# A change to a kernel

A Trainium2 kernel in Tile. Each change is traced through the code before it is run; then its result is given, and at the end why.

## The inputs

From the reference program:

~~~python
D_MODEL = 1024
BATCH = 1
SEQ = 1024
DEPTH = 1
ATT_HEADS = 16
ATT_KV_HEADS = 4
ATT_GROUP = ATT_HEADS // ATT_KV_HEADS
ATT_HEAD_DIM = 64
WINDOW = 128
DN_HEADS = 8
DN_HEAD_DIM = 128
CONV_K = 4
CHUNK = 64
D_FF = 4 * D_MODEL
ATT_Q_W = ATT_HEADS * ATT_HEAD_DIM
ATT_KV_W = ATT_KV_HEADS * ATT_HEAD_DIM
DN_W = DN_HEADS * DN_HEAD_DIM
IN_SPLITS = (ATT_Q_W, ATT_KV_W, ATT_KV_W, DN_W, DN_W, DN_W, DN_W, DN_HEADS, DN_HEADS, D_MODEL, D_MODEL)
D_IN = ATT_Q_W + 2 * ATT_KV_W + 4 * DN_W + 2 * DN_HEADS + 2 * D_MODEL
ALPHA = (2 * DEPTH) ** 0.25
BETA_INIT = (8 * DEPTH) ** -0.25
LN_EPS = 1e-5
RMS_EPS = 1e-6
ADA_SCALE = 0.2
kernel_name = "hybrid_swa_sink_gdn_parallel_deepnorm_adaln"
_drawn_inputs = setup_inputs
def setup_inputs(seed: int = 0) -> dict:
    key = jax.random.key(seed)
    ks = jax.random.split(key, 24)
    nrm = jax.random.normal
    L, D = DEPTH, D_MODEL
    dt = jnp.exp(jax.random.uniform(ks[8], (L, DN_HEADS), minval=np.log(1e-3), maxval=np.log(1e-1)))
    return {
        "x": nrm(ks[0], (BATCH, SEQ, D), jnp.float32),
        "c": nrm(ks[1], (BATCH, D), jnp.float32),
        "w_ada": nrm(ks[2], (L, D, 6 * D), jnp.float32) * (ADA_SCALE * D ** -0.5),
        "b_ada": nrm(ks[3], (L, 6 * D), jnp.float32) * 0.01,
        "w_in": nrm(ks[4], (L, D, D_IN), jnp.float32) * D ** -0.5,
        "conv_w": nrm(ks[5], (L, CONV_K, 3 * DN_W), jnp.float32) * CONV_K ** -0.5,
        "a_log": jnp.log(jax.random.uniform(ks[6], (L, DN_HEADS), minval=1.0, maxval=16.0)),
        "dt_bias": dt + jnp.log(-jnp.expm1(-dt)),
        "sinks": nrm(ks[7], (L, ATT_HEADS), jnp.float32),
        "dn_norm_w": 1.0 + 0.02 * nrm(ks[9], (L, DN_HEAD_DIM), jnp.float32),
        "w_oa": nrm(ks[10], (L, ATT_Q_W, D), jnp.float32) * ATT_Q_W ** -0.5,
        "w_ob": nrm(ks[11], (L, DN_W, D), jnp.float32) * DN_W ** -0.5,
        "w_out": nrm(ks[12], (L, D, D), jnp.float32) * (BETA_INIT * D ** -0.5),
        "ln1_g": 1.0 + 0.02 * nrm(ks[13], (L, D), jnp.float32),
        "ln1_b": 0.02 * nrm(ks[14], (L, D), jnp.float32),
        "w_ff1": nrm(ks[15], (L, D, D_FF), jnp.float32) * D ** -0.5,
        "b_ff1": 0.02 * nrm(ks[16], (L, D_FF), jnp.float32),
        "w_ff2": nrm(ks[17], (L, D_FF, D), jnp.float32) * (BETA_INIT * D_FF ** -0.5),
        "b_ff2": 0.02 * nrm(ks[18], (L, D), jnp.float32),
        "ln2_g": 1.0 + 0.02 * nrm(ks[19], (L, D), jnp.float32),
        "ln2_b": 0.02 * nrm(ks[20], (L, D), jnp.float32),
    }
def setup_inputs(seed=0):
    import zlib
    import numpy as np
    out = dict(_drawn_inputs(seed))
    spreads = {}
    factors = {'b_ada': 4.918,
     'sinks': 200.0,
     'dn_norm_w': 24.949,
     'ln1_b': 2.77,
     'b_ff1': 4.669,
     'b_ff2': 4.067,
     'ln2_g': 22.849,
     'ln2_b': 23.695,
     'w_oa': 4.531,
     'ln1_g': 2.677}
    for name, (base, spread) in spreads.items():
        noise = np.random.default_rng([zlib.crc32(name.encode()), seed]).standard_normal(out[name].shape)
        drawn = base * np.exp(spread * noise) if base else spread * noise
        out[name] = __import__('jax').numpy.asarray(drawn.astype(out[name].dtype))
    for name, factor in factors.items():
        out[name] = (out[name] * factor).astype(out[name].dtype)
    return out
~~~

## The kernel

This version passes the check below. Parts that the changes do not touch are left out, as marked.

~~~python
import heapq
from contextlib import ExitStack
import concourse.bass as bass
import concourse.tile as tile
from concourse import mybir
from concourse._compat import with_exitstack
from concourse.masks import make_identity
F32 = mybir.dt.float32
F32R = mybir.dt.float32r
BF16 = mybir.dt.bfloat16
AF = mybir.ActivationFunctionType
ALU = mybir.AluOpType
# ... lines 13 to 15 left out
P = 128
D = 1024
S = 1024
KT = D // P
NT = S // P
HALF = 512
# ... lines 22 to 29 left out
def hybrid_layer_kernel(ctx: ExitStack, tc: tile.TileContext,
# ... lines 31 to 35 left out
    w_ada, b_ada, w_in, conv_w = w_ada[0], b_ada[0], w_in[0], conv_w[0]
# ... lines 37 to 40 left out
    V, A, G, T = nc.vector, nc.scalar, nc.gpsimd, nc.tensor
    const = ctx.enter_context(tc.tile_pool(name="const", bufs=1))
    wp = ctx.enter_context(tc.tile_pool(name="wp", bufs=4))
    big = ctx.enter_context(tc.tile_pool(name="big", bufs=1))
    ps = ctx.enter_context(tc.tile_pool(name="ps", bufs=2, space=PSUM))
    dram = ctx.enter_context(tc.tile_pool(name="dram", bufs=1, space=DRAM))
    def psum(tag, bufs, name=None):
# ... lines 48 to 52 left out
    attn_d = dram.tile([KT, P, S], F32, name="attn_d")
# ... lines 54 to 56 left out
    og_d = dram.tile([KT, P, S], F32, name="og_d")
    kt_d = dram.tile([8, P, S], F32, name="kt_d")
    kd_d = dram.tile([8, P, S], F32, name="kd_d")
    e_d = dram.tile([8, P, S], F32, name="e_d")
    re_d = dram.tile([8, P, S], F32, name="re_d")
# ... lines 62 to 78 left out
    amask = const.tile([P, 2 * P], F32, name="amask")
# ... lines 80 to 90 left out
    c_col = const.tile([P, KT], F32, name="c_col")
    nc.sync.dma_start(out=c_col, in_=c.rearrange("(k p) -> p k", p=P))
    rows_a = wp.tile([P, P], F32, tag="wl", name="rows_a")
    rows_b = wp.tile([P, P], F32, tag="wl", name="rows_b")
# ... lines 95 to 97 left out
    for src, n in ((b_ada, 48), (ln1_g, KT), (ln1_b, KT), (b_ff1, D_FF // P), (dn_norm_w, 1)):
# ... lines 99 to 103 left out
    for dst, src in ((cols, rows_a), (convc, rows_b)):
        t = psum("a", 2)
        T.transpose(t[:, 0:P], src, ident)
        V.tensor_copy(out=dst, in_=t[:, 0:P])
    bada, g1c, b1c = cols[:, 0:48], cols[:, 48:56], cols[:, 56:64]
    bf1, normw = cols[:, 64:96], cols[:, 96:97]
    convw = convc[:, 0:96].rearrange("p (j k) -> p j k", j=4)
    sinkc = const.tile([P, 16], F32, name="sinkc")
    nc.gpsimd.dma_start(out=sinkc, in_=sinks[None, :].partition_broadcast(P))
    dtb = const.tile([P, 8], F32, name="dtb")
    nc.gpsimd.dma_start(out=dtb, in_=dt_bias[None, :].partition_broadcast(P))
    alog = const.tile([P, 8], F32, name="alog")
    nc.gpsimd.dma_start(out=alog, in_=a_log[None, :].partition_broadcast(P))
    A.activation(out=c_col, in_=c_col, func=AF.Silu)
# ... lines 118 to 134 stand in the diff
    CH, NL = 2, 6
    NF = D_FF // P
# ... lines 137 to 150 stand in the diff
        wseq += [in_cols(w_in, col + h * P) for col in (C_DQ, C_DV, C_Z)]
    wseq += [in_cols(w_oa, f * P) for f in range(KT)] + [in_cols(w_ob, f * P) for f in range(KT)]
    for q in range(4):
        for kh in range(2):
            wseq.append((w_out[kh * 512:(kh + 1) * 512, q * Q:(q + 1) * Q].rearrange("(k p) c -> p k c", p=P),
                         [P, 4, Q], None))
    def ff2_rows(f, spare=None):
        return (w_ff2[f * P:(f + 1) * P, :], [P, D], spare)
    wseq += [in_cols(w_ff1, f * P) for f in range(CH)]
    for i in range(NC):
        n = CH if i < NC - 1 else 4
        wseq += [in_cols(w_ff1, (CH * (i + 1) + f) * P) for f in range(n)]
# ... lines 163 to 175 stand in the diff
        res = []
        for half in range(2):
            sl = slice(half * HALF, (half + 1) * HALF)
            t = mm_tile()
            for k in range(KT):
                T.matmul(t, lhsT=wh[:, k, :], rhs=xh[k][:, sl], start=k == 0, stop=False)
                T.matmul(t, lhsT=wh[:, k, :], rhs=xl[k][:, sl], start=False, stop=False)
                T.matmul(t, lhsT=wl[:, k, :], rhs=xh[k][:, sl], start=False, stop=k == KT - 1)
            res.append(t)
        return res
    halves = [slice(0, HALF), slice(HALF, 2 * HALF)]
    events, count, order = [], [0], [0]
# ... lines 188 to 220 stand in the diff
            t = wp.tile([P, 4, n], F32, tag=tag, name="adaw")
            nc.sync.dma_start(out=t, in_=w_ada[kh * 512:(kh + 1) * 512, lo:lo + n].rearrange("(k p) c -> p k c", p=P))
            ts.append(t)
        m = n // P
        if rows:
# ... lines 226 to 228 left out
            acc = pool.tile([1, n], F32, tag="adarow", name="adarow", bufs=2)
            A.activation(out=acc, in_=t[0:1, 0:n], func=AF.Copy)
        else:
            acc = pool.tile([P, n], F32, tag="adaacc", name="adaacc", bufs=2)
# ... lines 233 to 243 left out
        V.tensor_tensor(out=dst, in0=t[:, 0:m], in1=bada[:, lo // P:lo // P + m], op=ALU.add)
# ... lines 245 to 252 left out
    gp_pool = tc.tile_pool(name="gp", bufs=2, side="right")
    gpool = gp_pool.__enter__()
    vhl_pool = tc.tile_pool(name="vhl", bufs=1, side="right")
# ... lines 256 to 262 left out
    with tc.tile_pool(name="p0", bufs=1, side="right") as p0:
# ... lines 264 to 308 left out
    beta, g, negegc, ekd, last = (small(n) for n in ("beta", "g", "negegc", "ekd", "last"))
    irk, rk, nbrk2, brk, kdc = (small(n) for n in ("irk", "rk", "nbrk2", "brk", "kdc"))
# ... lines 311 to 313 left out
    with tc.tile_pool(name="pa", bufs=2, side="right") as pa:
# ... lines 315 to 376 left out
                re = pa.tile([P, S], F32, tag="re", name="re", bufs=1)
                e = pa.tile([P, S], F32, tag="e", name="e")
                dl = pa.tile([P, NT, P], F32, tag="dl", name="dl", bufs=1)
# ... lines 380 to 396 left out
            pad = pool.tile([P, S + 4], F32, tag="pad", name="pad", bufs=bufs)
# ... lines 398 to 405 left out
        for h in range(8):
            kT = pa.tile([P, S], F32, tag="kT", name="kT")
# ... lines 408 to 410 left out
            junk = pa.tile([P, P], F32, tag="junk", name="junk")
            tps = []
            for half in range(2):
                tp = psum("b", 2)
                for j in range(4):
                    n = 4 * half + j
                    T.transpose(tp[:, j * P:(j + 1) * P], kT[:, n * P:(n + 1) * P], ident)
                    A.activation(out=junk, in_=tp[:, j * P:(j + 1) * P], func=AF.Square,
                                 accum_out=ssk[:, n, h:h + 1])
# ... lines 420 to 426 left out
            kd = pa.tile([P, S], F32, tag="kd", name="kd", bufs=1)
# ... lines 428 to 441 left out
                                           scalar=nbrk2[:, n, h:h + 1], in1=e[:, n * P:(n + 1) * P],
                                           op0=ALU.mult, op1=ALU.mult)
            for b in range(2):
                r = slice(64 * b, 64 * b + 64)
# ... lines 446 to 455 stand in the diff
    pb = pb_pool.__enter__()
    M = so.tile([P, 64, 64], F32, name="M")
    Mf = M.rearrange("p s c -> p (s c)")
# ... lines 459 to 461 left out
    def solve_step(s):
        w = 63 - s
        t = so.tile([P, 1024], F32, tag="st", name="stt", bufs=1)
        tv = t[:, 0:s * w].rearrange("p (a b) -> p a b", a=s)
        V.tensor_tensor(out=tv, in0=bc(M[:, 0:s, s:s + 1], [P, s, w]),
                        in1=bc(M[:, s:s + 1, s + 1:64], [P, s, w]), op=ALU.mult)
        V.tensor_tensor(out=M[:, 0:s, s + 1:64], in0=M[:, 0:s, s + 1:64], in1=tv, op=ALU.add)
    def solve_store():
        nc.gpsimd.dma_start(out=tt_d.rearrange("h b n s c -> (h b n) (s c)"), in_=Mf)
    def solve_store_t(q):
        t = so.tile([P, 16, 64], F32, tag="st", name="tc", bufs=1)
# ... lines 473 to 479 stand in the diff
    for s in range(1, 63):
        at(SOL0 + (SOL1 - SOL0) * acc_c // sum(cost), solve_step, s)
# ... lines 482 to 498 stand in the diff
        hh = pb.tile([P, S], F32R, tag=f"khh{i}", name="khh", bufs=1)
# ... lines 500 to 509 stand in the diff
        qss[j] = qs
        def done(half, pt):
            sl = halves[half]
            for i in range(2):
                r = slice(64 * i, 64 * i + 64)
                o = slice(64 - 64 * i, 128 - 64 * i)
                A.activation(out=qs[i][r, sl], in_=pt[r], func=AF.Copy, scale=0.125)
                V.scalar_tensor_tensor(out=qs[i][o, sl], in0=pt[r], scalar=0.125,
                                       in1=qs[i][r, sl].bitcast(F32), op0=ALU.mult, op1=ALU.subtract)
        return done
    def gate_done(i):
        t = gpool.tile([P, S], F32, tag="gate", name="gate")
        def done(half, pt):
            A.activation(out=t[:, halves[half]], in_=pt, func=AF.Copy)
            if half == 1:
                nc.sync.dma_start(out=(ga_d if i < KT else gb_d)[i % KT], in_=t)
        return done
    att = {}
    def att_scores(s):
        j, n = s // 8, s % 8
        hh, ll = kks[j // 2]
        qs = qss[j]
        lo = max(n - 1, 0) * P
        W = (n + 1) * P - lo
        mo = 2 * P - W
        sc = psum("a", 2)
        sm = pb.tile([P, 2, 2 * P], F32, tag="sm", name="sm")
        st = pb.tile([P, 12], F32, tag="stat", name="stat")
        for i in range(2):
# ... lines 539 to 558 stand in the diff
        tp = psum("b", 2)
        for b in range(nb):
            for i in range(2):
                T.transpose(tp[:, (2 * b + i) * P:(2 * b + i + 1) * P], sm[:, i, b * P:(b + 1) * P], ident)
# ... lines 563 to 569 stand in the diff
        ph, pl_, nb = att.pop(s)
        av = psum("c", 1)
        for b in range(nb):
            vt = vhl[:, max(n - 1, 0) + b, j // 2, :]
# ... lines 574 to 609 stand in the diff
        def done(half, pt):
# ... lines 611 to 620 stand in the diff
        return slice(n * P, (n + 1) * P)
# ... lines 622 to 628 stand in the diff
        dl = nc.gpsimd.dma_start
        for i in range(2):
            r = slice(64 * i, 64 * i + 64)
            dl(out=L21[r], in_=l21_d[h, :, i::2, :])
# ... lines 633 to 645 stand in the diff
        Z = d["Z"] = big4("Z", shape=[P, 4, 64], bufs=1)
        zp = psum("b", 2)
        for n in range(NT):
# ... lines 649 to 655 stand in the diff
        xp = psum("b", 2)
        for n in range(NT):
            r, o = slice(64 * (n % 2), 64 * (n % 2) + 64), slice(64 - 64 * (n % 2), 128 - 64 * (n % 2))
# ... lines 659 to 788 stand in the diff
        heads[h]["vT"] = pce.tile([P, S], F32, tag="vT", name="vT")
# ... lines 790 to 814 stand in the diff
        if sec in (2, 5):
            b = p2.tile([1, HALF], F32, tag="adab", name="adab", bufs=1)
            nc.gpsimd.dma_start(out=b, in_=b_ada[None, lo:lo + HALF])
            T.matmul(t[0:1, :], lhsT=ones[:, 0:1], rhs=acc, start=True, stop=True)
            V.scalar_tensor_tensor(out=b, in0=t[0:1, :], scalar=1.0, in1=b, op0=ALU.add, op1=ALU.add)
            nc.gpsimd.dma_start(out=gt_d[f // 2:f // 2 + 1, halves[half]], in_=b)
        else:
            dst = (sh2 if sec == 3 else sc2)[:, 4 * half:4 * half + 4]
            for j in range(4):
                T.matmul(t[:, j:j + 1], lhsT=acc[:, j * P:(j + 1) * P], rhs=ones[:, 0:1], start=True, stop=True)
            V.tensor_tensor(out=dst, in0=t[:, 0:4], in1=bada[:, lo // P:lo // P + 4], op=ALU.add)
            if sec == 4:
                V.tensor_scalar(out=dst, in0=dst, scalar1=1.0, scalar2=None, op0=ALU.add)
        if f == 7:
            V.tensor_tensor(out=b1c, in0=b1c, in1=sc2, op=ALU.mult)
            V.tensor_tensor(out=sh2, in0=b1c, in1=sh2, op=ALU.add)
            V.tensor_tensor(out=sc2, in0=g1c, in1=sc2, op=ALU.mult)
# ... lines 832 to 866 stand in the diff
    mh, ml = [None] * KT, [None] * KT
# ... lines 868 to 875 stand in the diff
        def done(half, pt):
            sl = halves[half]
            V.tensor_tensor(out=sg[:, sl], in0=pt, in1=sg[:, sl], op=ALU.mult)
            V.tensor_tensor(out=sg[:, sl], in0=sg[:, sl], in1=ta[:, sl], op=ALU.add)
            split(mh[f][:, sl], ml[f][:, sl], sg[:, sl])
# ... lines 881 to 890 stand in the diff
            V.bn_stats(out=st[:, 6 * half:6 * half + 6], in_=r[:, halves[half]])
        V.bn_aggr(out=st[:, 12:14], in_=st[:, 0:12])
        A.activation(out=st[:, 14:15], in_=st[:, 13:14], func=AF.Sqrt, bias=eps_ln)
        V.reciprocal(out=st[:, 15:16], in_=st[:, 14:15])
    def row(dst, src):
        nc.gpsimd.dma_start(out=dst, in_=src[None, :].partition_broadcast(P))
    u2h = [big2.tile([P, S], F32R, tag=f"h{k}", name=f"u2h{k}") for k in range(KT)]
    u2l = [big2.tile([P, S], F32R, tag=f"l{k}", name=f"u2l{k}") for k in range(KT)]
    with tc.tile_pool(name="pe", bufs=2, side="right") as pe:
# ... lines 900 to 902 left out
        for q in range(4):
            qs_ = slice(q * Q, (q + 1) * Q)
            wt = next_w(2)
            for t in range(NT):
# ... lines 907 to 910 left out
                for k in range(KT):
                    wh, wl = wt[k // 4]
# ... lines 913 to 927 left out
                st = pe.tile([P, 16], F32, tag="st", name="st")
# ... lines 929 to 952 left out
    with tc.tile_pool(name="pf", bufs=2, side="right") as pf:
        acc = [big.tile([P, D], F32, tag=f"h{t}", name="acc") for t in range(NT)]
        def ff1(f):
            pst = fm_unit(u2h, u2l)
            hh = pf.tile([P, S], F32R, tag="hh", name="hh", bufs=6)
            hl = big.tile([P, S], F32R, tag=f"l{f % 6}", name="hl")
# ... lines 959 to 966 left out
        def ff2(fs, hs, first=False, last=False):
# ... lines 968 to 992 left out
                    st = pf.tile([P, 16], F32, tag="st", name="st")
# ... lines 994 to 1006 left out
        V.tensor_tensor(out=G2, in0=G2, in1=B2, op=ALU.mult)
        row(B2, ln1_b)
        V.scalar_tensor_tensor(out=B2, in0=B2, scalar=ALPHA, in1=G2, op0=ALU.mult, op1=ALU.add)
        row(G2, ln1_g)
        V.tensor_scalar(out=G2, in0=G2, scalar1=ALPHA, scalar2=None, op0=ALU.mult)
        def residual(t):
            r = pf.tile([P, D], F32, tag="hh", name="rr", bufs=6)
# ... lines 1014 to 1038 left out
        fs = list(range(NF - NL, NF))
        ff2(fs, [hs[f] for f in fs], last=True)
# ... lines 1041 to 1050 left out
    arrays, args = {}, []
# ... lines 1052 to 1055 left out
    for i, (shape, dtype) in enumerate(_OUTS):
# ... lines 1057 to 1063 left out
~~~

## The check

Each version is built for the chip and then run in the instruction-level simulator with its race detector on. The run must end, and the outputs must be finite and agree with the reference within bounds. A version can fail by a data race, a semaphore race, a deadlock, NaN or inf, wrong values, a read of memory that it has not written, or a refusal by the build. The simulator fills memory that was never written with NaN and refuses most reads of bytes that still belong to an earlier tile. Tile gives a tile its slot at its first write; tiles of one tag take their slots in the order in which the code first writes them, while other ready work may be reordered; a deadlock over slots is found when the kernel is built.

## Change 1, to the kernel above

~~~diff
--- before.py
+++ after.py
@@ -118,17 +118,15 @@
     def split(hi, lo, src):
         A.activation(out=hi, in_=src, func=AF.Copy)
         V.tensor_tensor(out=lo, in0=src, in1=hi.bitcast(F32), op=ALU.subtract)
-    def load_split(src, shape, spare):
+    def load_raw(src, shape, spare):
         raw = wp.tile(shape, F32, tag="wr", name="wr", bufs=2)
         nc.sync.dma_start(out=raw, in_=src)
+        return raw, shape, spare
+    def parts_of(raw, shape, spare):
         if spare is None:
-            hi = wp.tile(shape, F32R, tag="wh", name="wh")
-            lo = wp.tile(shape, F32R, tag="wl", name="wl")
-        else:
-            hi = big2.tile(shape, F32R, tag=f"h{spare}", name="swh")
-            lo = big2.tile(shape, F32R, tag=f"l{spare}", name="swl")
-        split(hi, lo, raw)
-        return hi, lo
+            return wp.tile(shape, F32R, tag="wh", name="wh"), wp.tile(shape, F32R, tag="wl", name="wl")
+        return (big2.tile(shape, F32R, tag=f"h{spare}", name="swh"),
+                big2.tile(shape, F32R, tag=f"l{spare}", name="swl"))
     def in_cols(w, col):
         return (w[:, col:col + P].rearrange("(k p) c -> p k c", p=P), [P, KT, P], None)
     Q = 256
@@ -137,14 +135,17 @@
     NC = (NF - NL) // CH
     wseq = [in_cols(w_in, C_DK + h * P) for h in range(8)]
     gates = [C_GA + f * P for f in range(KT)] + [C_GB + f * P for f in range(KT)]
-    units_b = [("g", 0), ("g", 1), ("k", 0), ("q", 0)]
-    gi_ = 2
-    for j in range(8):
-        grp = ([("k", 1)] if j == 2 else []) + ([("q", j + 1)] if j < 7 else [])
-        while len(grp) < (3 if j < 7 else 1):
-            grp.append(("g", gi_))
+    units_b, gi_, qi_, ki_ = [], 0, 0, 0
+    for kind in "kqggqggqggqkqggqggqggqgggg":
+        if kind == "g":
+            units_b.append((kind, gi_))
             gi_ += 1
-        units_b += grp
+        elif kind == "q":
+            units_b.append((kind, qi_))
+            qi_ += 1
+        else:
+            units_b.append((kind, ki_))
+            ki_ += 1
     for kind, i in units_b:
         wseq.append(in_cols(w_in, gates[i] if kind == "g" else (C_KA if kind == "k" else C_QA) + i * P))
     for h in range(8):
@@ -163,13 +164,18 @@
         wseq += [ff2_rows(CH * i + f) for f in range(CH)]
     wseq += [in_cols(w_ff1, f * P) for f in range(NF - 2, NF)]
     wseq += [ff2_rows(NF - NL + f, None if f < 4 else f) for f in range(NL)]
-    ready = []
+    ready, raws = [], []
     AHEAD = 2
     def next_w(n=1):
-        while len(ready) < n + AHEAD and wseq:
-            if wseq[0][2] is not None and len(ready) >= n:
-                break
-            ready.append(load_split(*wseq.pop(0)))
+        while len(ready) < n + AHEAD and (raws or wseq):
+            if not raws:
+                if wseq[0][2] is not None and len(ready) >= n:
+                    break
+                raws.append(load_raw(*wseq.pop(0)))
+            r = raws.pop(0)
+            hi, lo = parts_of(*r)
+            split(hi, lo, r[0])
+            ready.append((hi, lo))
         return [ready.pop(0) for _ in range(n)]
     def fm_unit(xh, xl):
         wh, wl = next_w()[0]
@@ -188,33 +194,56 @@
     def at(p, f, *args):
         order[0] += 1
         heapq.heappush(events, (p, order[0], f, args))
+    def after(n, f, *args):
+        at(count[0] + n, f, *args)
     def run_events(p):
         while events and events[0][0] <= p:
             _, _, f, args = heapq.heappop(events)
             f(*args)
+    def drain_events():
+        while events:
+            count[0] = max(count[0], events[0][0])
+            run_events(count[0])
+    def stream_w():
+        while len(raws) < 2 and wseq:
+            raws.append(load_raw(*wseq.pop(0)))
+        hi, lo = ready.pop(0)
+        def part(hl, raw, p):
+            split(hl[0][:, p], hl[1][:, p], raw[:, p])
+        def start():
+            if raws:
+                r = raws.pop(0)
+                hl = parts_of(*r)
+                ready.append(hl)
+                m = r[1][1] // 2
+                for i in range(2):
+                    after(16 * i, part, hl, r[0], slice(m * i, m * i + m))
+        after(16, start)
+        return hi, lo
     def stream_unit(xh, xl, done, interleave=False):
-        wh, wl = next_w()[0]
+        wh, wl = stream_w()
         ts = [None, None]
         def step(half, k):
             sl = halves[half]
             if k == 0:
                 ts[half] = mm_tile()
-            for w, xx in ((wh, xh), (wh, xl), (wl, xh)):
+            for m in range(3):
+                w, xx = ((wh, xh), (wh, xl), (wl, xh))[m]
                 run_events(count[0])
-                T.matmul(ts[half], lhsT=w[:, k, :], rhs=xx[k][:, sl], start=k == 0 and xx is xh and w is wh,
-                         stop=k == KT - 1 and w is wl)
+                T.matmul(ts[half], lhsT=w[:, k, :], rhs=xx[k][:, sl], start=k == 0 and m == 0,
+                         stop=k == KT - 1 and m == 2)
                 count[0] += 1
         if interleave:
             for k in range(KT):
                 for half in range(2):
                     step(half, k)
             for half in range(2):
-                done(half, ts[half])
+                after(1, done, half, ts[half])
         else:
             for half in range(2):
                 for k in range(KT):
                     step(half, k)
-                done(half, ts[half])
+                after(1, done, half, ts[half])
     def ada_cols(pool, dst, lo, n, tag, plus, rows):
         ts = []
         for kh in range(2):
@@ -446,10 +475,10 @@
                 nc.gpsimd.dma_start(out=md_d[h, b].rearrange("n s c -> s n c"), in_=mt[r, :, r])
             nc.gpsimd.dma_start(out=l21_d[h], in_=mt[0:64, :, 64:128])
     pv_pool.__exit__(None, None, None)
-    manual = tc.manual_schedule(engines={mybir.EngineType.PE})
+    manual = tc.manual_schedule(engines={mybir.EngineType.PE, mybir.EngineType.DVE, mybir.EngineType.Activation})
     manual.__enter__()
     Q0 = 48 * len(units_b)
-    SLOT0, SLOT, LAG = 220, 17, 24
+    SLOT0, SLOT, TURN, VAL = 128, 17, 21, 33
     psol_pool = tc.tile_pool(name="psol", bufs=1)
     so = psol_pool.__enter__()
     pb_pool = tc.tile_pool(name="pb", bufs=2, side="right")
@@ -473,7 +502,7 @@
         V.tensor_copy(out=t, in_=M[:, :, 16 * q:16 * q + 16].rearrange("p s c -> p c s"))
         nc.gpsimd.dma_start(out=t_d.rearrange("h b n c s -> (h b n) (c s)")[:, q * 1024:(q + 1) * 1024],
                             in_=t.rearrange("p c s -> p (c s)"))
-    SOL0, SOL1 = 90, 1180
+    SOL0, SOL1 = 60, 1130
     cost = [s * (63 - s) + 80 for s in range(1, 63)]
     at(SOL0, solve_init)
     acc_c = 0
@@ -482,17 +511,13 @@
         acc_c += cost[s - 1]
     at(SOL1, solve_store)
     for q in range(4):
-        at(SOL1 + 5 * q, solve_store_t, q)
-    at(SOL1 + 40, lambda: psol_pool.__exit__(None, None, None))
+        at(SOL1 + 6 + 8 * q, solve_store_t, q)
     kks, qss, kraw = {}, {}, {}
     def k_done(u):
         t = pb.tile([P, S], F32, tag="ks", name="ks", bufs=1)
         kraw[u] = t
         def done(half, pt):
             A.activation(out=t[:, halves[half]], in_=pt, func=AF.Copy)
-            if u == 0 and half == 1:
-                k_parts(0, 0)
-                k_parts(0, 1)
         return done
     def k_parts(u, i):
         t = kraw[u]
@@ -500,10 +525,13 @@
         ll = pb.tile([P, S], F32R, tag=f"kll{i}", name="kll", bufs=1)
         r = slice(64 * i, 64 * i + 64)
         o = slice(64 - 64 * i, 128 - 64 * i)
-        A.activation(out=hh[r], in_=t[r], func=AF.Copy)
-        A.activation(out=hh[o], in_=t[r], func=AF.Copy)
-        V.tensor_tensor(out=ll[r], in0=t[r], in1=hh[r].bitcast(F32), op=ALU.subtract)
-        V.tensor_copy(out=ll[o], in_=ll[r].bitcast(F32))
+        def part(sl):
+            A.activation(out=hh[r, sl], in_=t[r, sl], func=AF.Copy)
+            V.tensor_tensor(out=ll[r, sl], in0=t[r, sl], in1=hh[r, sl].bitcast(F32), op=ALU.subtract)
+            A.activation(out=hh[o, sl], in_=t[r, sl], func=AF.Copy)
+            V.tensor_copy(out=ll[o, sl], in_=ll[r, sl].bitcast(F32))
+        for half in range(2):
+            after(7 * half, part, halves[half])
         kks[2 * u + i] = (hh, ll)
     def q_done(j):
         qs = [pb.tile([P, S], F32R, tag=f"qs{i}", name="qs") for i in range(2)]
@@ -539,20 +567,29 @@
             o = sc[:, i * 2 * P:i * 2 * P + W]
             T.matmul(o, lhsT=qs[i][:, n * P:(n + 1) * P], rhs=hh[:, lo:lo + W], start=True, stop=False)
             T.matmul(o, lhsT=qs[i][:, n * P:(n + 1) * P], rhs=ll[:, lo:lo + W], start=False, stop=True)
-        for i in range(2):
-            V.tensor_tensor_reduce(out=sm[:, i, 0:W], in0=sc[:, i * 2 * P:i * 2 * P + W], in1=amask[:, mo:mo + W],
-                                   scale=1.0, scalar=sinkc[:, 2 * j + i:2 * j + i + 1], op0=ALU.add, op1=ALU.max,
-                                   accum_out=st[:, i:i + 1])
-        V.tensor_scalar(out=st[:, 2:4], in0=st[:, 0:2], scalar1=-1.0, scalar2=None, op0=ALU.mult)
-        V.tensor_tensor(out=st[:, 4:6], in0=sinkc[:, 2 * j:2 * j + 2], in1=st[:, 0:2], op=ALU.subtract)
-        for i in range(2):
-            A.activation(out=sm[:, i, 0:W], in_=sm[:, i, 0:W], func=AF.Exp, bias=st[:, 2 + i:3 + i],
-                         accum_out=st[:, 6 + i:7 + i])
-        A.activation(out=st[:, 4:6], in_=st[:, 4:6], func=AF.Exp)
-        V.tensor_tensor(out=st[:, 8:10], in0=st[:, 6:8], in1=st[:, 4:6], op=ALU.add)
-        V.reciprocal(out=st[:, 10:12], in_=st[:, 8:10])
-        for i in range(2):
-            A.activation(out=sm[:, i, 0:W], in_=sm[:, i, 0:W], func=AF.Copy, scale=st[:, 10 + i:11 + i])
+        def top():
+            for i in range(2):
+                V.tensor_tensor_reduce(out=sm[:, i, 0:W], in0=sc[:, i * 2 * P:i * 2 * P + W],
+                                       in1=amask[:, mo:mo + W], scale=1.0,
+                                       scalar=sinkc[:, 2 * j + i:2 * j + i + 1], op0=ALU.add, op1=ALU.max,
+                                       accum_out=st[:, i:i + 1])
+            V.tensor_scalar(out=st[:, 2:4], in0=st[:, 0:2], scalar1=-1.0, scalar2=None, op0=ALU.mult)
+            V.tensor_tensor(out=st[:, 4:6], in0=sinkc[:, 2 * j:2 * j + 2], in1=st[:, 0:2], op=ALU.subtract)
+        def expo():
+            for i in range(2):
+                A.activation(out=sm[:, i, 0:W], in_=sm[:, i, 0:W], func=AF.Exp, bias=st[:, 2 + i:3 + i],
+                             accum_out=st[:, 6 + i:7 + i])
+            A.activation(out=st[:, 4:6], in_=st[:, 4:6], func=AF.Exp)
+        def inv():
+            V.tensor_tensor(out=st[:, 8:10], in0=st[:, 6:8], in1=st[:, 4:6], op=ALU.add)
+            V.reciprocal(out=st[:, 10:12], in_=st[:, 8:10])
+        def scale():
+            for i in range(2):
+                A.activation(out=sm[:, i, 0:W], in_=sm[:, i, 0:W], func=AF.Copy, scale=st[:, 10 + i:11 + i])
+        after(2, top)
+        after(6, expo)
+        after(11, inv)
+        after(12, scale)
         att[s] = sm, W // P
     def att_turn(s):
         sm, nb = att.pop(s)
@@ -563,7 +600,12 @@
         F = nb * 2 * P
         ph = pb.tile([P, HALF], F32R, tag="ph", name="ph")
         pl_ = pb.tile([P, HALF], F32R, tag="pl", name="pl")
-        split(ph[:, 0:F], pl_[:, 0:F], tp[:, 0:F])
+        def parts():
+            A.activation(out=ph[:, 0:F], in_=tp[:, 0:F], func=AF.Copy)
+            after(2, low)
+        def low():
+            V.tensor_tensor(out=pl_[:, 0:F], in0=tp[:, 0:F], in1=ph[:, 0:F].bitcast(F32), op=ALU.subtract)
+        after(2, parts)
         att[s] = ph, pl_, nb
     def att_values(s):
         j, n = s // 8, s % 8
@@ -574,36 +616,44 @@
             T.matmul(av[:, 0:256], lhsT=vt, rhs=ph[:, b * 256:(b + 1) * 256], start=b == 0, stop=False)
             T.matmul(av[:, 0:256], lhsT=vt, rhs=pl_[:, b * 256:(b + 1) * 256], start=False, stop=b == nb - 1)
         bot = pb.tile([64, 256], F32, tag="bot", name="bot")
-        A.activation(out=bot, in_=av[64:128, 0:256], func=AF.Copy)
-        if n % 2 == 0:
-            att["at"] = pb.tile([P, 2 * P], F32, tag="at", name="at")
-        o = att["at"]
-        for i in range(2):
-            V.tensor_tensor(out=o[64 * i:64 * i + 64, (n % 2) * P:(n % 2 + 1) * P],
-                            in0=av[0:64, i * P:(i + 1) * P], in1=bot[:, i * P:(i + 1) * P], op=ALU.add)
-        if n % 2 == 1:
-            nc.gpsimd.dma_start(out=attn_d[j, :, (n - 1) * P:(n + 1) * P], in_=o)
+        def top():
+            A.activation(out=bot, in_=av[64:128, 0:256], func=AF.Copy)
+            after(1, join)
+        def join():
+            if n % 2 == 0:
+                att["at"] = pb.tile([P, 2 * P], F32, tag="at", name="at")
+            o = att["at"]
+            for i in range(2):
+                V.tensor_tensor(out=o[64 * i:64 * i + 64, (n % 2) * P:(n % 2 + 1) * P],
+                                in0=av[0:64, i * P:(i + 1) * P], in1=bot[:, i * P:(i + 1) * P], op=ALU.add)
+            if n % 2 == 1:
+                nc.gpsimd.dma_start(out=attn_d[j, :, (n - 1) * P:(n + 1) * P], in_=o)
+        after(2, top)
     def slot(s):
         return SLOT0 + SLOT * s
     for s in range(64):
         at(slot(s), att_scores, s)
-        at(slot(s) + LAG, att_turn, s)
-        at(slot(s) + 2 * LAG, att_values, s)
-    at(max(slot(16) + 4, 48 * (units_b.index(("k", 1)) + 1) + 12), k_parts, 1, 0)
-    at(slot(32) + 4, k_parts, 1, 1)
+        at(slot(s) + TURN, att_turn, s)
+        at(slot(s) + VAL, att_values, s)
+    at(51, k_parts, 0, 0)
+    at(65, k_parts, 0, 1)
+    at(max(slot(15) + 1, 48 * (units_b.index(("k", 1)) + 1) + 4), k_parts, 1, 0)
+    at(max(slot(31) + 1, 48 * (units_b.index(("k", 1)) + 1) + 18), k_parts, 1, 1)
     makers = {"g": gate_done, "k": k_done, "q": q_done}
     for kind, i in units_b:
         stream_unit(uh, ul, makers[kind](i))
+    psol_pool.__exit__(None, None, None)
     pce_pool = tc.tile_pool(name="pce", bufs=1)
     pce = pce_pool.__enter__()
-    pools = {}
-    def open_pc():
-        pb_pool.__exit__(None, None, None)
-        vhl_pool.__exit__(None, None, None)
-        pools["pc"] = tc.tile_pool(name="pc", bufs=2, side="right")
-        pools["p"] = pools["pc"].__enter__()
+    pb_pool.__exit__(None, None, None)
+    vhl_pool.__exit__(None, None, None)
+    pc_pool = tc.tile_pool(name="pc", bufs=2, side="right")
+    pc = pc_pool.__enter__()
     def big4(tag, dtype=F32, shape=None, bufs=2):
-        return pools["p"].tile(shape or [P, S], dtype, tag=tag, name=tag, bufs=bufs)
+        return pc.tile(shape or [P, S], dtype, tag=tag, name=tag, bufs=bufs)
+    TTs = [pc.tile([P, NT, P], F32, name=f"TT{i}", bufs=1) for i in range(2)]
+    for TT in TTs:
+        V.memset(TT[64:128, :, 0:64], 0.0)
     def conv_done(pool, wi, dst):
         pad = pool.tile([P, S + 4], F32, tag="pad", name="pad", bufs=1)
         V.memset(pad[:, 0:3], 0.0)
@@ -611,10 +661,12 @@
             sl = halves[half]
             A.activation(out=pad[:, 3 + half * HALF:3 + (half + 1) * HALF], in_=pt, func=AF.Copy)
             A.activation(out=dst[:, sl], in_=pt, func=AF.Copy, scale=convw[:, 3, wi:wi + 1])
-            for j in (2, 1, 0):
+            def tap(j):
                 V.scalar_tensor_tensor(out=dst[:, sl], in0=pad[:, j + half * HALF:j + (half + 1) * HALF],
                                        scalar=convw[:, j, wi:wi + 1], in1=dst[:, sl], op0=ALU.mult, op1=ALU.add)
-            A.activation(out=dst[:, sl], in_=dst[:, sl], func=AF.Silu)
+            for j in range(3):
+                after(4 + 3 * j, tap, 2 - j)
+            after(13, lambda: A.activation(out=dst[:, sl], in_=dst[:, sl], func=AF.Silu))
         return done
     heads = [dict() for _ in range(8)]
     def chunk(n):
@@ -622,7 +674,7 @@
     def hd_load(h):
         d = heads[h]
         d["kT"], d["kd"], d["E"], d["Re"] = big4("kT"), big4("kd"), big4("E"), big4("Re", bufs=1)
-        TT = d["TT"] = big4("TT", shape=[P, NT, P])
+        TT = d["TT"] = TTs[h % 2]
         T1 = d["T1"] = big4("T1", shape=[P, 4, 64])
         L21 = d["L21"] = big4("L21", shape=[P, 4, 64])
         T2o = d["T2o"] = big4("T2o", shape=[64, 4, 64])
@@ -633,13 +685,10 @@
             dl(out=T1[r], in_=t_d[h, 0, i::2].rearrange("n a s -> a n s"))
             dl(out=TT[r, :, r], in_=tt_d[h, i].rearrange("n s c -> s n c"))
         dl(out=T2o, in_=tt_d[h, 1, 1::2].rearrange("n s c -> s n c"))
-        dl(out=d["kT"], in_=kt_d[h])
-        dl(out=d["E"], in_=e_d[h])
-        dl(out=d["Re"], in_=re_d[h])
-        dl(out=d["kd"], in_=kd_d[h])
-        V.memset(TT[64:128, :, 0:64], 0.0)
-        d["ssq"] = pools["p"].tile([P, NT], F32, tag="ssq", name="ssq")
-        d["sso"] = pools["p"].tile([P, NT], F32, tag="sso", name="sso")
+        for t, src in (("kT", kt_d), ("E", e_d), ("Re", re_d), ("kd", kd_d)):
+            nc.sync.dma_start(out=d[t], in_=src[h])
+        d["ssq"] = pc.tile([P, NT], F32, tag="ssq", name="ssq")
+        d["sso"] = pc.tile([P, NT], F32, tag="sso", name="sso")
         d["vr"], d["o"] = big4("vr"), big4("o")
     def hd_z(h):
         d = heads[h]
@@ -649,7 +698,7 @@
             r, o = slice(64 * (n % 2), 64 * (n % 2) + 64), slice(64 - 64 * (n % 2), 128 - 64 * (n % 2))
             m = n // 2
             T.matmul(zp[o, m * 64:(m + 1) * 64], lhsT=d["L21"][r, m, :], rhs=d["T1"][r, m, :], start=True, stop=True)
-        A.activation(out=Z.rearrange("p n s -> p (n s)"), in_=zp[:, 0:256], func=AF.Copy)
+        after(2, lambda: A.activation(out=Z.rearrange("p n s -> p (n s)"), in_=zp[:, 0:256], func=AF.Copy))
     def hd_x(h):
         d = heads[h]
         TT, Z = d["TT"], d["Z"]
@@ -659,130 +708,148 @@
             m = n // 2
             T.matmul(xp[r, m * 64:(m + 1) * 64], lhsT=Z[o, m, :],
                      rhs=d["T2o"][:, m, :] if n % 2 else TT[64:128, n, 64:128], start=True, stop=True)
-        for i in range(2):
-            A.activation(out=TT[0:64, i::2, 64:128],
-                         in_=xp[64 * i:64 * i + 64, 0:256].rearrange("p (n c) -> p n c", n=4), func=AF.Copy)
+        def put():
+            for i in range(2):
+                A.activation(out=TT[0:64, i::2, 64:128],
+                             in_=xp[64 * i:64 * i + 64, 0:256].rearrange("p (n c) -> p n c", n=4), func=AF.Copy)
+        after(2, put)
     def junk():
-        return pools["p"].tile([P, P], F32, tag="junk", name="junk")
+        return pc.tile([P, P], F32, tag="junk", name="junk")
     def hd_qturn(h, half):
         d = heads[h]
         tp = psum("b", 2)
         for j in range(4):
             T.transpose(tp[:, chunk(j)], d["qT"][:, chunk(4 * half + j)], ident)
-        for j in range(4):
+        def sq(j):
             n = 4 * half + j
             A.activation(out=junk(), in_=tp[:, chunk(j)], func=AF.Square, accum_out=d["ssq"][:, n:n + 1])
+        for j in range(4):
+            after(2 + j, sq, j)
     def hd_kq(h, half):
         d = heads[h]
         kq = psum("b", 2)
         for j in range(4):
             cs = chunk(4 * half + j)
             T.matmul(kq[:, chunk(j)], lhsT=d["kT"][:, cs], rhs=d["qT"][:, cs], start=True, stop=True)
-        for j in range(4):
+        def low(j):
             n = 4 * half + j
             V.scalar_tensor_tensor(out=d["E"][:, chunk(n)], in0=kq[:, chunk(j)], scalar=rk[:, n, h:h + 1],
                                    in1=d["E"][:, chunk(n)], op0=ALU.mult, op1=ALU.mult)
-        sl = halves[half]
-        V.tensor_tensor(out=d["qT"][:, sl], in0=d["qT"][:, sl], in1=d["Re"][:, sl], op=ALU.mult)
+        def dec():
+            sl = halves[half]
+            V.tensor_tensor(out=d["qT"][:, sl], in0=d["qT"][:, sl], in1=d["Re"][:, sl], op=ALU.mult)
+        for j in range(4):
+            after(3 + j, low, j)
+        after(8, dec)
     def hd_vturn(h, half):
         d = heads[h]
         tp = psum("b", 2)
         for j in range(4):
             T.transpose(tp[:, chunk(j)], d["vT"][:, chunk(4 * half + j)], ident)
-        for j in range(4):
+        def put(j):
             n = 4 * half + j
             V.tensor_scalar(out=d["vr"][:, chunk(n)], in0=tp[:, chunk(j)], scalar1=irk[:, n, h:h + 1], scalar2=None,
                             op0=ALU.mult)
+        for j in range(4):
+            after(2 + j, put, j)
     def hd_a(h, n):
         d = heads[h]
         if n:
             kS = psum("a", 2)
             T.matmul(kS[:, 0:P], lhsT=d["kT"][:, chunk(n)], rhs=d["St"], start=True, stop=True)
-            rhs = d["rhs"] = pools["p"].tile([P, P], F32, tag="rhs", name="rhs")
-            V.scalar_tensor_tensor(out=rhs, in0=kS[:, 0:P], scalar=negegc[:, n, h:h + 1], in1=d["vr"][:, chunk(n)],
-                                   op0=ALU.mult, op1=ALU.add)
+            rhs = d["rhs"] = pc.tile([P, P], F32, tag="rhs", name="rhs")
+            after(1, lambda: V.scalar_tensor_tensor(out=rhs, in0=kS[:, 0:P], scalar=negegc[:, n, h:h + 1],
+                                                    in1=d["vr"][:, chunk(n)], op0=ALU.mult, op1=ALU.add))
         else:
             d["rhs"] = d["vr"][:, chunk(0)]
     def hd_b(h, n):
         d = heads[h]
         Wp = psum("a", 2)
         T.matmul(Wp[:, 0:P], lhsT=d["TT"][:, n, :], rhs=d["rhs"], start=True, stop=True)
-        vn = d["vn"] = pools["p"].tile([P, P], F32, tag="vn", name="vn")
-        A.activation(out=vn, in_=Wp[:, 0:P], func=AF.Copy, scale=brk[:, n, h:h + 1])
+        vn = d["vn"] = pc.tile([P, P], F32, tag="vn", name="vn")
+        after(1, lambda: A.activation(out=vn, in_=Wp[:, 0:P], func=AF.Copy, scale=brk[:, n, h:h + 1]))
     def hd_c(h, n):
         d = heads[h]
         cs = chunk(n)
-        S2 = None
+        S1, vn = d.get("St"), d["vn"]
         if n < NT - 1:
             sp = psum("a", 2)
-            T.matmul(sp[:, 0:P], lhsT=d["kd"][:, cs], rhs=d["vn"], start=True, stop=True)
-            S2 = pools["p"].tile([P, P], F32, tag="St", name="St")
-            if n:
-                V.scalar_tensor_tensor(out=S2, in0=d["St"], scalar=last[:, n, h:h + 1], in1=sp[:, 0:P],
-                                       op0=ALU.mult, op1=ALU.add)
-            else:
-                V.tensor_copy(out=S2, in_=sp[:, 0:P])
+            T.matmul(sp[:, 0:P], lhsT=d["kd"][:, cs], rhs=vn, start=True, stop=True)
+            S2 = d["St"] = pc.tile([P, P], F32, tag="St", name="St")
+            def state():
+                if n:
+                    V.scalar_tensor_tensor(out=S2, in0=S1, scalar=last[:, n, h:h + 1], in1=sp[:, 0:P],
+                                           op0=ALU.mult, op1=ALU.add)
+                else:
+                    V.tensor_copy(out=S2, in_=sp[:, 0:P])
+            after(1, state)
         op_ = psum("c", 1)
         if n:
-            T.matmul(op_[:, 0:P], lhsT=d["qT"][:, cs], rhs=d["St"], start=True, stop=False)
-        T.matmul(op_[:, 0:P], lhsT=d["E"][:, cs], rhs=d["vn"], start=n == 0, stop=True)
-        A.activation(out=junk(), in_=op_[:, 0:P], func=AF.Square, accum_out=d["sso"][:, n:n + 1])
-        V.tensor_copy(out=d["o"][:, cs], in_=op_[:, 0:P])
-        d["St"] = S2
+            T.matmul(op_[:, 0:P], lhsT=d["qT"][:, cs], rhs=S1, start=True, stop=False)
+        T.matmul(op_[:, 0:P], lhsT=d["E"][:, cs], rhs=vn, start=n == 0, stop=True)
+        def put():
+            A.activation(out=junk(), in_=op_[:, 0:P], func=AF.Square, accum_out=d["sso"][:, n:n + 1])
+            V.tensor_copy(out=d["o"][:, cs], in_=op_[:, 0:P])
+        after(4, put)
     def hd_norm(h):
         d = heads[h]
-        fs = pools["p"].tile([P, NT], F32, tag="fs", name="fs")
+        fs = pc.tile([P, NT], F32, tag="fs", name="fs")
         V.tensor_scalar(out=fs, in0=d["ssq"], scalar1=RMS_EPS * P * P, scalar2=None, op0=ALU.mult)
         V.tensor_tensor(out=fs, in0=fs, in1=d["sso"], op=ALU.add)
         A.activation(out=fs, in_=fs, func=AF.Sqrt, scale=1.0 / P, bias=eps_q)
-        V.reciprocal(out=fs, in_=fs)
-        for n in range(NT):
+        def sc(n):
+            if n == 0:
+                V.reciprocal(out=fs, in_=fs)
             V.tensor_scalar(out=d["o"][:, chunk(n)], in0=d["o"][:, chunk(n)], scalar1=fs[:, n:n + 1], scalar2=None,
                             op0=ALU.mult)
+        for n in range(NT):
+            after(11 + n, sc, n)
     def hd_out(h, half):
         d = heads[h]
         tp = psum("b", 2)
         for j in range(4):
             T.transpose(tp[:, chunk(j)], d["o"][:, chunk(4 * half + j)], ident)
-        V.scalar_tensor_tensor(out=d["sz"][:, halves[half]], in0=tp, scalar=normw, in1=d["sz"][:, halves[half]],
-                               op0=ALU.mult, op1=ALU.mult)
-        if half == 1:
-            nc.gpsimd.dma_start(out=og_d[h], in_=d["sz"])
+        def put():
+            V.scalar_tensor_tensor(out=d["sz"][:, halves[half]], in0=tp, scalar=normw, in1=d["sz"][:, halves[half]],
+                                   op0=ALU.mult, op1=ALU.mult)
+            if half == 1:
+                nc.gpsimd.dma_start(out=og_d[h], in_=d["sz"])
+        after(2, put)
     def sz_done(h):
         def done(half, pt):
             if half == 0:
                 heads[h]["sz"] = big4("sz")
             A.activation(out=heads[h]["sz"][:, halves[half]], in_=pt, func=AF.Silu)
         return done
-    OPEN = slot(63) + 2 * LAG + 2
-    at(OPEN, open_pc)
     HOP = 6
     for h in range(8):
         b = Q0 + 144 * h
-        late = max(OPEN + 1, b)
-        at(late, hd_load, h)
+        at(b, hd_load, h)
         for half in range(2):
-            at(max(b + 48 + 24 * half, late + 10), hd_qturn, h, half)
-            at(max(b + 54 + 24 * half, late + 24), hd_kq, h, half)
-            at(b + 97 + 24 * half, hd_vturn, h, half)
-        at(late + 24, hd_z, h)
-        at(late + 32, hd_x, h)
-        R = b + 138
+            at(b + 50 + 24 * half, hd_qturn, h, half)
+            at(b + 54 + 24 * half, hd_kq, h, half)
+            at(b + 98 + 24 * half, hd_vturn, h, half)
+        at(b + 30, hd_z, h)
+        at(b + 38, hd_x, h)
+        R = b + 140
         for n in range(NT):
             at(R + 3 * HOP * n, hd_a, h, n)
             at(R + 3 * HOP * n + HOP, hd_b, h, n)
             at(R + 3 * HOP * n + 2 * HOP, hd_c, h, n)
         at(R + 3 * HOP * NT, hd_norm, h)
-        at(R + 3 * HOP * NT + 24, hd_out, h, 0)
-        at(R + 3 * HOP * NT + 30, hd_out, h, 1)
-    ah, al = [None] * KT, [None] * KT
+        at(R + 3 * HOP * NT + 19, hd_out, h, 0)
+        at(R + 3 * HOP * NT + 24, hd_out, h, 1)
+    ah, al, araw = [None] * KT, [None] * KT, [None] * KT
     def attn_load(k):
-        raw = (wp.tile([P, S], F32, tag="wr", name="ar", bufs=2) if k % 2 else
-               gpool.tile([P, S], F32, tag="gate", name="ar"))
-        nc.sync.dma_start(out=raw, in_=attn_d[k])
+        ga, re = (gpool, "gate", 2), (pc, "Re", 1)
+        pool, tag, n = (ga, ga, re, (pce, "pad", 1), (pce, "vT", 1), ga, ga, re)[k]
+        araw[k] = pool.tile([P, S], F32, tag=tag, name="ar", bufs=n)
+        nc.sync.dma_start(out=araw[k], in_=attn_d[k])
+    def attn_split(k):
         ah[k] = big.tile([P, S], F32R, tag=f"h{k}", name="ah")
         al[k] = big.tile([P, S], F32R, tag=f"l{k}", name="al")
-        split(ah[k], al[k], raw)
+        for half in range(2):
+            split(ah[k][:, halves[half]], al[k][:, halves[half]], araw[k][:, halves[half]])
     for h in range(8):
         heads[h]["qT"] = pce.tile([P, S], F32, tag="qT", name="qT", bufs=2)
         stream_unit(uh, ul, conv_done(pce, h, heads[h]["qT"]))
@@ -790,25 +857,27 @@
         stream_unit(uh, ul, conv_done(pce, 16 + h, heads[h]["vT"]))
         if h == 7:
             for k in range(KT):
-                at(count[0] + 6 * (k + 1), attn_load, k)
+                at(count[0] + (0, 0, 0, 14, 30, 13, 19, 25)[k], attn_load, k)
+                at(count[0] + 6 * (k + 1) + 1, attn_split, k)
         stream_unit(uh, ul, sz_done(h), interleave=h == 7)
-    def ada_sum(p2, f):
-        sec, half = (2, 5, 3, 4)[f // 2], f % 2
-        lo = sec * D + half * HALF
-        acc = p2.tile([P, HALF], F32, tag="adaacc", name="adaacc", bufs=4)
-        for kq in range(4):
-            w2 = p2.tile([P, 2, HALF], F32, tag="adaq", name="adaq", bufs=3)
-            nc.sync.dma_start(out=w2, in_=w_ada[kq * 256:(kq + 1) * 256, lo:lo + HALF]
-                              .rearrange("(k p) c -> p k c", p=P))
-            for j in range(2):
-                k = 2 * kq + j
-                if k == 0:
-                    V.tensor_scalar(out=acc, in0=w2[:, j, :], scalar1=c_col[:, 0:1], scalar2=None, op0=ALU.mult)
-                else:
-                    V.scalar_tensor_tensor(out=acc, in0=w2[:, j, :], scalar=c_col[:, k:k + 1], in1=acc,
-                                           op0=ALU.mult, op1=ALU.add)
-        return acc
-    def ada_part(p2, f, acc):
+    accs = {}
+    def ada_load(f, kq):
+        lo = (2, 5, 3, 4)[f // 2] * D + (f % 2) * HALF
+        w2 = p2.tile([P, 2, HALF], F32, tag="adaq", name="adaq", bufs=3)
+        nc.sync.dma_start(out=w2, in_=w_ada[kq * 256:(kq + 1) * 256, lo:lo + HALF]
+                          .rearrange("(k p) c -> p k c", p=P))
+        if kq == 0:
+            accs[f] = p2.tile([P, HALF], F32, tag="adaacc", name="adaacc", bufs=3)
+        for j in range(2):
+            after(18 + 4 * j, ada_add, accs[f], w2[:, j, :], 2 * kq + j)
+        if kq == 3:
+            after(30, ada_part, f, accs[f])
+    def ada_add(acc, w, k):
+        if k == 0:
+            V.tensor_scalar(out=acc, in0=w, scalar1=c_col[:, 0:1], scalar2=None, op0=ALU.mult)
+        else:
+            V.scalar_tensor_tensor(out=acc, in0=w, scalar=c_col[:, k:k + 1], in1=acc, op0=ALU.mult, op1=ALU.add)
+    def ada_part(f, acc):
         sec, half = (2, 5, 3, 4)[f // 2], f % 2
         lo = sec * D + half * HALF
         t = psum("a", 2)
@@ -832,35 +901,37 @@
     def ya_done(f):
         t = gpool.tile([P, S], F32, tag="gate", name="ga")
         nc.gpsimd.dma_start(out=t, in_=ga_d[f])
-        A.activation(out=t, in_=t, func=AF.Sigmoid)
+        after(20, lambda: A.activation(out=t, in_=t, func=AF.Sigmoid))
         def done(half, pt):
             V.tensor_tensor(out=t[:, halves[half]], in0=pt, in1=t[:, halves[half]], op=ALU.mult)
             if half == 1:
                 nc.gpsimd.dma_start(out=ta_d[f], in_=t)
         return done
     YA = Q0 + 48 * 24
-    CLOSE = R + 3 * HOP * NT + 32
+    CLOSE = R + 3 * HOP * NT + 30
     oh, ol = [None] * KT, [None] * KT
     def og_load(k):
-        oh[k] = pools["b"].tile([P, S], F32R, tag=f"h{k}", name=f"oh{k}")
-        ol[k] = pools["b"].tile([P, S], F32R, tag=f"l{k}", name=f"ol{k}")
-        raw = wp.tile([P, S], F32, tag="wr", name="or", bufs=2)
+        raw = p2.tile([P, S], F32, tag="adaq", name="or", bufs=3)
         nc.sync.dma_start(out=raw, in_=og_d[k])
-        split(oh[k], ol[k], raw)
+        oh[k] = big2.tile([P, S], F32R, tag=f"h{k}", name=f"oh{k}")
+        ol[k] = big2.tile([P, S], F32R, tag=f"l{k}", name=f"ol{k}")
+        for half in range(2):
+            after(18 + 4 * half, lambda s: split(oh[k][:, s], ol[k][:, s], raw[:, s]), halves[half])
     def open_p2():
-        pools["pc"].__exit__(None, None, None)
+        nonlocal big2, p2, p2_pool
+        pc_pool.__exit__(None, None, None)
         pce_pool.__exit__(None, None, None)
-        pools["b"] = ctx.enter_context(tc.tile_pool(name="big2", bufs=1))
-        pools["p2c"] = tc.tile_pool(name="p2", bufs=2, side="right")
-        pools["p2"] = pools["p2c"].__enter__()
-        for k in range(KT):
-            at(CLOSE + 8 + 24 * k, og_load, k)
-        for f in range(KT):
-            at(CLOSE + 12 + 44 * f, ada_go, f)
-    accs = {}
-    def ada_go(f):
-        accs[f] = ada_sum(pools["p2"], f)
-        at(count[0] + 120, lambda: ada_part(pools["p2"], f, accs[f]))
+        big2 = ctx.enter_context(tc.tile_pool(name="big2", bufs=1))
+        p2_pool = tc.tile_pool(name="p2", bufs=2, side="right")
+        p2 = p2_pool.__enter__()
+        uses = []
+        for i in range(32):
+            if i < KT:
+                uses.append((og_load, i))
+            uses.append((ada_load, i // 4, i % 4))
+        for i, u in enumerate(uses):
+            after(2 + 13 * i, *u)
+    big2 = p2 = p2_pool = None
     at(CLOSE, open_p2)
     for f in range(KT):
         stream_unit(ah, al, ya_done(f), interleave=f == 0)
@@ -868,8 +939,8 @@
     def yb_done(f):
         sg = gpool.tile([P, S], F32, tag="gate", name="sg")
         nc.gpsimd.dma_start(out=sg, in_=gb_d[f])
-        A.activation(out=sg, in_=sg, func=AF.Sigmoid)
-        ta = pools["p2"].tile([P, S], F32, tag="adaq", name="ta", bufs=3)
+        after(16, lambda: A.activation(out=sg, in_=sg, func=AF.Sigmoid))
+        ta = p2.tile([P, S], F32, tag="ta", name="ta", bufs=1)
         nc.gpsimd.dma_start(out=ta, in_=ta_d[f])
         mh[f] = big.tile([P, S], F32R, tag=f"h{f}", name="mh")
         ml[f] = big.tile([P, S], F32R, tag=f"l{f}", name="ml")
@@ -881,10 +952,9 @@
         return done
     for f in range(KT):
         stream_unit(oh, ol, yb_done(f))
-    run_events(10 ** 9)
+    drain_events()
     manual.__exit__(None, None, None)
-    big2 = pools["b"]
-    pools["p2c"].__exit__(None, None, None)
+    p2_pool.__exit__(None, None, None)
     gp_pool.__exit__(None, None, None)
     def stats(r, st):
         for half in range(2):
~~~

### Trace

1. The diff, hunk by hunk.
 - `load_split` becomes `load_raw` plus `parts_of`, over tags `wr`, `wh`, `wl` and big2 `h`/`l`.
 - `units_b` comes from a string of 26 letters.
 - `next_w` gains `raws`.
 - `after`, `drain_events` and `stream_w` are new. `stream_unit` now queues `done` with `after(1, ...)` where it used to call it.
 - `manual_schedule` now covers PE, DVE and Activation, and the slot constants change.
 - Solver times change; `k_parts`, softmax, turn and value evictions become events.
 - pc and pce open straight-line, and `TTs` are two standing tiles with one memset each.
 - `conv_done` taps (tag `pad`, one buffer) become events.
 - Head steps, `attn_load`/`attn_split`, the ada steps, `og_load` and `ta` (its own tag, one buffer) are re-timed.

2. Units. The letters `kqggqggqggqkqggqggqggqgggg` hold 2 k, 8 q and 16 g, so 26 units and Q0 = 1248. The q units sit at indices 1, 4, 7, 10, 12, 15, 18 and 21. Their second `done` comes at 97, 241, 385, 529, 625, 769, 913 and 1057. Slots 8j start at 128, 264, 400, 536, 672, 808, 944 and 1080, each later. Does a `qs` rotation meet a live reader? j = 2 is first written at 361, and j = 0 is last read at slot 7, which is 247. j = 7 is written at 1033, and j = 5 is last read at slot 47, which is 927. Both close.

3. k parts. `ks` for u = 0 is complete at 49; parts run at 51 and 58, then 65 and 72, before slot 0 at 128. For u = 1, unit 11 ends at 576 with `done` at 577. `k_parts(1, 0)` is at 580, after slot 15 (383) and before slot 32 (672). `k_parts(1, 1)` is at 656, one after slot 31 (655), and its first reader is slot 48 (944). The order holds.

4. Attention events. From a slot start: `top` +2, `expo` +6, `inv` +11, `scale` +12, turn +21, `parts` +23, `low` +25, values +33, then `top` +35 and `join` +36. `sm` has two buffers, and slot s+2 first writes it at +36, after the turn at +21. Bank `c` is read at +35 and +36 and rewritten at +50. Slot 63 starts at 1199 and joins at 1235, before 1248, where pb and vhl close. Solver stores end at 1130 + 30 = 1160, before psol closes. All events on those pools are already emitted.

5. Weights. `start` comes 16 matmuls into a unit and splits at +16 and +32. The next raw load is emitted at the following unit's start, when that raw's readers are all emitted. Two `wr` slots suffice, with one raw waiting and one new.

6. TT. Each `TTs` tile has its lower-left block zeroed once. Later writers are `TT[r, :, r]` (diagonal blocks) and `put` at `TT[0:64, i::2, 64:128]`, neither of which touches that block. Head h reads TT last in `hd_b` at b + 140 + 126 + 6 = b + 272; head h+2 loads at b + 288. Whether the two tiles get separate tags rests on `name=f"TT{i}"`, as for `M` and `amask`, which also pass only a name.

7. Deferred `done` against tiles first written at unit start. Which `done` makers write something when called? `gate_done`, `k_done` and `q_done` do not. `ya_done` and `yb_done` start a DMA from gpsimd, which the manual list does not hold. `conv_done` does: `pad = pool.tile([P, S + 4], F32, tag="pad", name="pad", bufs=1)` followed by `V.memset(pad[:, 0:3], 0.0)`, on DVE, which the list now holds.

8. Head 0 by hand, b = 1248.
 - The q unit calls `conv_done(pce, h, ...)` at count 1248; pad A gets its memset and takes the only slot.
 - Half 0's `done` is at 1273, with taps at 1277, 1280 and 1283.
 - The last matmul takes the count to 1296, and `after(1, done, half, ts[half])` queues half 1's `done` at 1297.
 - `stream_unit` returns. The next call evaluates its argument `conv_done(pce, 16 + h, ...)` at count 1296, so pad B's memset is emitted on DVE here.
 - Only then does `run_events` reach 1297, which emits the Activation write `pad[:, 3 + half * HALF:...]` of pad A. Taps of pad A on DVE follow at 1301, 1304 and 1307.

9. Can pad B's memset proceed? It is B's first write, so it needs the one `pad` slot. That slot is free only once every accessor of A is done. The three half-1 taps are accessors of A, and they stand behind the memset in DVE's program order. With DVE in `manual_schedule(engines={... DVE, Activation})` that order is fixed. So the memset waits for the taps and the taps wait behind the memset. Could the taps be hoisted? That was open only while DVE was outside the manual set; before the change, moreover, `done` ran at unit end, so all of A's accesses preceded B's memset. The Trainium skill adds that VectorE's queue is strict FIFO, so the chip does not reorder either.

10. Does another line close it? `pce` gives `pad` `bufs=1` explicitly, and no drain of events stands between the q and v units. From v to the next head's q there is a z unit of 48 matmuls, so only q to v is affected, once in each of the eight heads. The cycle holds.

11. Remaining places.
 - `vT` half 1 gets its Silu at b + 97 + 13 = b + 110, and its turn is at b + 122.
 - `qT` half 1 is done at b + 62, and its turn is at b + 74.
 - `attn_load` into `pad` at b + 96 + 14 = b + 110 follows the v unit's last tap at b + 107, and into `vT` at b + 126 follows the transposes at b + 122.
 - `ta` with one buffer is reloaded by a gpsimd DMA, which can wait for the preceding `done` without blocking DVE.

 These add no fault.

12. Weighing. The `pad` cycle is built into the program order of DVE and does not depend on timing. It comes at head 0 and would be found when slots are assigned during the build. Nothing else traced fails earlier. The forecast is a deadlock over the single `pad` slot.

Verdict before the run: it deadlocks (chance of passing: 8 in 100).

### Result

The version deadlocked.

~~~text
DeadlockException: Deadlock detected!
Tile pad_6489 (needed by I-6490, InstMemset from kernel.py::659) is waiting for a slot of tag 'pad' (without tag= or offset=, a tile's tag is its name) of pool 'pce' (bufs=1); all of that tag's slots are held by pad_6376.
Tile wr_6607 (needed by I-6608, InstDMACopy from kernel.py::123) is waiting for a slot of tag 'wr' (without tag= or offset=, a tile's tag is its name) of pool 'wp' (bufs=2); all of that tag's slots are held by wr_6378, wr_6491.
Tile Re_6700 (needed by I-6713, InstDMACopy from kernel.py::689) is waiting for a slot of tag 'Re' (without tag= or offset=, a tile's tag is its name) of pool 'pc' (bufs=1); all of that tag's slots are held by Re_6384.
Tile kT_7151 (needed by I-7165, InstDMACopy from kernel.py::689) is waiting for a slot of tag 'kT' (without tag= or offset=, a tile's tag is its name) of pool 'pc' (bufs=2); all of that tag's slots are held by kT_6381, kT_6697.
Tile E_7153 (needed by I-7166, InstDMACopy from kernel.py::689) is waiting for a slot of tag 'E' (without tag= or offset=, a tile's tag is its name) of pool 'pc' (bufs=2); all of that tag's slots are held by E_6383, E_6699.
Tile kd_7152 (needed by I-7168, InstDMACopy from kernel.py::689) is waiting for a slot of tag 'kd' (without tag= or offset=, a tile's tag is its name) of pool 'pc' (bufs=2); all of that tag's slots are held by kd_6382, kd_6698.
Tile ar_9934 (needed by I-9935, InstDMACopy from kernel.py::847) is waiting for a slot of tag 'gate' of pool 'gp' (bufs=2); all of that tag's slots are held by ar_9874, ar_9876.
Tile L21_7632 (needed by I-7634, InstDMACopy from kernel.py::684) is waiting for a slot of tag 'L21' (without tag= or offset=, a tile's tag is its name) of pool 'pc' (bufs=2); all of that tag's slots are held by L21_6702, L21_7156.
[cut]
~~~

## Trying a fix

Steps 8 and 9 found this. pad_6489 is head 0's v-unit pad, I-6490 its memset on DVE, and pad_6376 the q-unit pad holding the only slot of pce. The printed message is cut. The memset must follow the q taps in DVE order, without another buffer.

~~~diff
--- before.py
+++ after.py
@@ -657,7 +657,8 @@
     def conv_done(pool, wi, dst):
         pad = pool.tile([P, S + 4], F32, tag="pad", name="pad", bufs=1)
-        V.memset(pad[:, 0:3], 0.0)
         def done(half, pt):
             sl = halves[half]
+            if half == 0:
+                V.memset(pad[:, 0:3], 0.0)
             A.activation(out=pad[:, 3 + half * HALF:3 + (half + 1) * HALF], in_=pt, func=AF.Copy)
             A.activation(out=dst[:, sl], in_=pt, func=AF.Copy, scale=convw[:, 3, wi:wi + 1])
~~~

The v memset moves to b + 73, past the q unit's last tap at b + 59, and still precedes the half-0 taps that read the zeros. Head 7's reuse of `pad` at b + 110 still follows its taps at b + 107. No space is added. The main risk is a fault hidden so far: two interleaved units now hold both results until the next unit's count 1, which needs a third bank from the left-out `mm_tile`, likely present. Chance of passing: 77 in 100.

The patched version passed the check.

The run confirms that moving the memset breaks the cycle, and the check finds no second fault; the patched version was not run on a chip. It cures the fault, giving up only the early clear beside the preceding unit's tail.

"the only slot of pce" is the only slot of tag `pad`. "without another buffer" is a choice only as far as the cycle goes; the space for one is not counted here. "which needs a third bank" guesses at left-out lines: the deferred reads sit on other engines, so with two banks the next matmul could simply wait for them, and a pass does not settle how many there are.

## Why change 1 failed

The rule that decides the case: on an engine under manual order, the first write of a tile cannot stand ahead of an access on that same engine that must finish before the tile's slot is free. The one slot of tag `pad` comes from `bufs=1`, and the fixed order from DVE's entry in `manual_schedule`.

Before the change, `done(half, ts[half])` ran inside its own unit, right after that half's last matmul was emitted, so all accesses of the old pad preceded the next memset, and only PE was in the manual list.

On a chip. The build stops while the instructions are being ordered, so no program exists and nothing reaches a chip.

The trace in hindsight. The forecast before the first run was right. Step 9, built on steps 7 and 8, decided it, and these hold. Step 10 also holds: only the passage from q to v is affected, since a z unit of 48 matmuls follows each v unit.

Two assumptions are settled. Step 6 took the two `TTs` tiles to have separate tags from their names, and the message states that a tile's tag is its name when none is given. Step 9 took the manual list to fix DVE order, which the deadlock bears out. Step 11 found no further fault, and the patched version's pass agrees with that.

To carry over. When a callback that finishes a unit is deferred and an engine is put under manual order, check each tile first written at the next unit's start: on that engine, its first write must come after the deferred accesses of the tile whose slot it takes. With one buffer that is the tile just before it.
